# A change to a kernel

A Trainium2 kernel in raw Bass. Each change is traced through the code before it is run; then its result is given, and at the end why.

## The inputs

From the reference program:

~~~python
D_MODEL = 1024
BATCH = 1
SEQ = 128
DEPTH = 2
DEC_BATCH = 1
DEC_SEQ = 1024
PAST_LEN = 128
GRID_W = 64
N_MIXERS = 2
N_HYENA = (DEPTH + 1) // 2
N_SSD = DEPTH // 2
RMS_EPS = 1e-6
HY_SHORT_W = 3
HY_EMB = 33
HY_BANDS = (HY_EMB - 1) // 2
HY_HIDDEN = 64
HY_SHORT_DECAY_FRAC = 0.3
HY_LONG_DECAY_FRAC = 1.5
HY_DECAY_TARGET = 1e-2
HY_MAX_DECAY = math.log(HY_DECAY_TARGET) / HY_SHORT_DECAY_FRAC
HY_MIN_DECAY = math.log(HY_DECAY_TARGET) / HY_LONG_DECAY_FRAC
SSD_D_INNER = 2 * D_MODEL
SSD_HEAD_DIM = 64
SSD_HEADS = SSD_D_INNER // SSD_HEAD_DIM
SSD_GROUPS = 4
SSD_STATE = 128
SSD_CONV_W = 5
SSD_CHUNK = 128
SSD_XBC = SSD_D_INNER + 2 * SSD_GROUPS * SSD_STATE
SSD_IN = SSD_D_INNER + SSD_XBC + 2 * SSD_HEADS
N_EXPERTS = 16
EXPERT_FF = 1024
EC_FACTOR = 2
kernel_name = 'hybrid_hyena_ssd_expert_choice_dit_step'
~~~

The reference program's inputs, by name, type and shape:

~~~text
x_prompt: float32 [1, 128, 1024]
x_sample: float32 [1, 1024, 1024]
state_ssd: float32 [1, 1, 2, 32, 64, 128]
c: float32 [1, 1024]
c_ctx: float32 [1024]
norm_g: float32 [2, 2, 1024]
ada_w: float32 [2, 1024, 6144]
ada_b: float32 [2, 6144]
hy_in_w: float32 [1, 1024, 3072]
hy_in_b: float32 [1, 3072]
hy_short_w: float32 [1, 3, 3072]
hy_short_b: float32 [1, 3072]
hy_f_w1: float32 [1, 33, 64]
hy_f_b1: float32 [1, 64]
hy_f_w2: float32 [1, 64, 64]
hy_f_b2: float32 [1, 64]
hy_f_w3: float32 [1, 64, 2048]
hy_f_freq: float32 [1, 64]
hy_f_bias: float32 [1, 1024]
hy_out_w: float32 [1, 1024, 1024]
ssd_in_w: float32 [1, 1024, 5184]
ssd_conv_w: float32 [1, 5, 3072]
ssd_conv_b: float32 [1, 3072]
ssd_dt_bias: float32 [1, 2, 32]
ssd_A_log: float32 [1, 2, 32]
ssd_D: float32 [1, 32]
ssd_norm_g: float32 [1, 2048]
ssd_out_w: float32 [1, 2048, 1024]
moe_router: float32 [2, 1024, 16]
moe_w_gate: float32 [2, 16, 1024, 1024]
moe_w_up: float32 [2, 16, 1024, 1024]
moe_w_down: float32 [2, 16, 1024, 1024]
final_norm_g: float32 [1024]
~~~

## The kernel

This version passes the check below. Parts that the changes do not touch are left out, as marked.

~~~python
from contextlib import ExitStack
import numpy as np
import concourse.bass as bass
from concourse import mybir
F32 = mybir.dt.float32
F32R = mybir.dt.float32r
U32 = mybir.dt.uint32
ALU = mybir.AluOpType
ACT = mybir.ActivationFunctionType
AX = mybir.AxisListType
P = 128
D = 1024
KD = D // P
TILES = 9
CTX_ROWS = 128
LAT = 1024
TOK = CTX_ROWS + LAT
CTX, LATENT = 0, 1
EPS = 1e-6
HALF = 512
# ... lines 21 to 23 left out
HEADS = 32
# ... lines 25 to 31 left out
CAP_CTX = 2 * CTX_ROWS // EXPERTS
SLOTS = CAP_LAT + CAP_CTX
GAPPED = TOK + 2
# ... lines 35 to 44 stand in the diff
def third(h, k, piece):
    return h[:, k, piece * THIRD:(piece + 1) * THIRD]
class Chain:
    def __init__(self, eng, sem, base=0):
        self.eng, self.sem, self.base, self.n = eng, sem, base, 0
    def step(self, ins):
        ins.then_inc(self.sem, 1)
        self.n += 1
        return self.base + self.n
    def link(self, ins):
        self.eng.wait_ge(self.sem, self.step(ins))
class Mem:
    def __init__(self, nc, ctx, prefix=""):
        self.nc, self.ctx, self.prefix, self.sems = nc, ctx, prefix, []
        ctx.callback(self.clear)
# ... lines 60 to 62 left out
    def sb(self, name, shape, dt=F32):
        return self.ctx.enter_context(self.nc.sbuf_tensor(self.prefix + name, shape, dt))
    def psum(self, name="banks"):
        return self.ctx.enter_context(self.nc.psum_tensor(self.prefix + name, [P, 8, HALF], F32))
    def sem(self, name):
        sem = self.nc.alloc_semaphore(name=self.prefix + name)
        self.sems.append(sem)
        return sem
ADA_SLOTS = 4
ADA_K = KD // ADA_SLOTS
FRONT_PIECES = 4
F_ROW = 16
COND_PAD = 32
class Modulation:
# ... lines 77 to 95 stand in the diff
        eng.wait_ge(self.s_acc, ADA_SLOTS * (n + 1))
def row_blocks(a):
    return a.rearrange("(n j w) -> j n w", j=4, w=P)
def phase_front(nc, io, keep):
    mod = keep["modulation"]
    rows = mod.rows
    with ExitStack() as ctx:
        m = Mem(nc, ctx, "front_")
        RING = 3
# ... lines 105 to 107 left out
        filt = keep["filter_net"]
        filt.weights(m)
        HF = 3
        w, split = keep["hy_w"], keep["hy_split"]
        s_wh, s_wl = keep["s_hy_lead"], keep["s_hy_rest"]
# ... lines 113 to 116 left out
        hf = m.sb("h", [P, HF, KD, P])
        st = m.sb("stats", [P, 2, 3])
        pb = keep["first_banks"]
# ... lines 120 to 127 left out
        s_dve = m.sem("dve")
# ... lines 129 to 140 left out
        s_ea = m.sem("evicted_act")
        s_ed = m.sem("evicted_dve")
        s_hi = m.sem("leading_ready")
# ... lines 144 to 149 stand in the diff
        def args(t, k):
            c = CTX if t == 0 else LATENT
            return keep["gain1"][:, 0, c, k:k + 1], keep["shift1"][:, 0, c, k:k + 1]
        with nc.Block() as block:
            @block.sync
            def _(sp):
                sp.dma_start(cond_rows[0:8, :], io["c_ctx"].rearrange("(k p) -> k p", p=P)).then_inc(s_c, 16)
                sp.dma_start(cond_rows[8:16, :], io["c"][0].rearrange("(k p) -> k p", p=P)).then_inc(s_c, 16)
# ... lines 158 to 164 stand in the diff
                        sp.wait_ge(s_xn, t - RING + 1)
                    sp.dma_start(xr[:, b, :], src(t)).then_inc(s_x[b], 16)
                    if t:
# ... lines 168 to 175 stand in the diff
                for n, name in enumerate(("hy_f_b1", "hy_f_b2", "hy_f_freq")):
                    for half in range(2):
# ... lines 178 to 183 left out
            def _(act):
# ... lines 185 to 197 left out
                def tile_evict(t):
                    act.wait_ge(s_xt, t + 1)
                    if t == 0:
# ... lines 201 to 215 stand in the diff
                for c in range(2):
                    act.activation(cond_t[:, :, c], pb[:, 0, 8 * c:8 * c + 8], ACT.Silu).then_inc(s_silu, 1)
# ... lines 218 to 222 left out
                filt.sine(act, 0)
                tile_stats(0)
                for t in range(TILES + 2):
                    if t + 1 < TILES:
                        tile_stats(t + 1)
                    if 1 <= t <= TILES:
# ... lines 229 to 240 stand in the diff
                pe.wait_ge(s_silu, 2)
                mod.product(pe, 0, pb[:, PIECE_BANK[0], 0:P])
                pe.wait_ge(s_stage, 16 * (len(keep["param_rows"]) + 6))
# ... lines 244 to 251 stand in the diff
                pe.wait_ge(s_row, FRONT_PIECES)
# ... lines 253 to 270 stand in the diff
                dve.memset(cond_t[:, :, :], 0.0).then_inc(s_pad, 1)
                dve.memset(rows[:, :, :], 0.0).then_inc(s_rows0, 1)
                ch.link(dve.memset(keep["eps"][:, :], EPS))
                dve.memset(st[:, :, :], 0.0).then_inc(s_pad, 1)
                def piece(n):
                    mod.finished(dve, n)
# ... lines 277 to 290 left out
                    dve.tensor_scalar(xn[:, b, :], xr[:, t % RING, :], st[:, b, 2:3], None, ALU.mult).then_inc(s_xn, 1)
                def tile_evict(t):
# ... lines 293 to 301 stand in the diff
                    dve.tensor_tensor(h_lo[:, :, t * P:(t + 1) * P], hf[:, t % HF, :, :],
                                      h_hi[:, :, t * P:(t + 1) * P].bitcast(F32), ALU.subtract).then_inc(s_lo, 1)
                dve.wait_ge(s_bias, 64)
                piece(0)
                dve.wait_ge(s_tr, 4)
# ... lines 307 to 314 stand in the diff
                for h in range(2):
                    dve.tensor_copy(keep["d_skip"][h * HEAD:(h + 1) * HEAD, :], d_all[h * HEAD:(h + 1) * HEAD, 0, h::2])
                tile_position(1)
                dve.wait_ge(s_mt, 1)
                turned = pb[:, MOD_BANK, :].rearrange("p (n j w) -> p n j w", n=FRONT_PIECES, j=4)
                for c in range(2):
                    modulation_columns(dve, keep, 0, c, slice(0, KD), turned[:, 0:2, :, c], turned[:, 2:4, :, c], s_gain)
                dve.wait_ge(s_gain, 4)
                for t in range(TILES + 3):
# ... lines 324 to 326 left out
                        tile_scale(t)
                    if t >= 3:
# ... lines 329 to 339 stand in the diff
    if scale is not None:
        gains = keep["prm"][:, 3, layer * KD + ks.start:layer * KD + ks.stop]
        dve.scalar_tensor_tensor(keep["gain1"][:, layer, c, ks].rearrange("p (n j) -> p n j", j=4), scale, 1.0,
                                 gains.rearrange("p (n j) -> p n j", j=4), ALU.add, ALU.mult).then_inc(s_gain, 1)
def phase_norm(nc, io, keep, layer):
    x_rows = io["x_dram"].rearrange("(t p) d -> t p d", p=P)
    with ExitStack() as ctx:
        m = Mem(nc, ctx, f"norm{layer}_")
        RING = 4
# ... lines 349 to 351 left out
        hf = m.sb("h", [P, 2, KD, P])
        st = m.sb("stats", [P, 2, 3])
        pb = m.psum()
# ... lines 355 to 360 left out
        s_ea = m.sem("evicted_act")
        s_ed = m.sem("evicted_dve")
        s_hi = m.sem("leading_ready")
        s_lo = m.sem("trailing_ready")
# ... lines 365 to 368 left out
        with nc.Block() as block:
# ... lines 370 to 378 left out
            def _(act):
# ... lines 380 to 390 left out
                def tile_evict(t):
                    act.wait_ge(s_tr, t + 1)
                    if t >= 2:
                        act.wait_ge(s_lo, t - 1)
                    for k in range(0, 4):
                        gain, shift = args(t, k)
                        act.activation(hf[:, t % 2, k, :], pb[:, 2 * (t % 2) + k // 4, (k % 4) * P:(k % 4 + 1) * P],
                                       ACT.Identity, bias=shift, scale=gain).then_inc(s_ea, 1)
                def tile_lead(t):
                    act.wait_ge(s_ea, 4 * t + 4)
                    act.wait_ge(s_ed, 4 * t + 4)
                    act.activation(h_hi[:, :, t * P:(t + 1) * P], hf[:, t % 2, :, :], ACT.Copy).then_inc(s_hi, 1)
# ... lines 403 to 411 left out
            def _(pe):
                for t in range(TILES):
                    pe.wait_ge(s_xn, t + 1)
                    if t >= 2:
                        pe.wait_ge(s_ea, 4 * (t - 1))
                        pe.wait_ge(s_ed, 4 * (t - 1))
# ... lines 418 to 422 left out
            def _(dve):
# ... lines 424 to 431 left out
                def tile_evict(t):
                    dve.wait_ge(s_tr, t + 1)
                    if t >= 2:
                        dve.wait_ge(s_lo, t - 1)
                    for k in range(4, KD):
                        gain, shift = args(t, k)
                        dve.tensor_scalar(hf[:, t % 2, k, :], pb[:, 2 * (t % 2) + k // 4, (k % 4) * P:(k % 4 + 1) * P],
                                          gain, shift, ALU.mult, ALU.add).then_inc(s_ed, 1)
                def tile_rest(t):
                    dve.wait_ge(s_hi, t + 1)
                    dve.tensor_tensor(h_lo[:, :, t * P:(t + 1) * P], hf[:, t % 2, :, :],
                                      h_hi[:, :, t * P:(t + 1) * P].bitcast(F32), ALU.subtract).then_inc(s_lo, 1)
# ... lines 444 to 452 left out
def hyena_weights(sp, io, keep, q):
    win = io["hy_in_w"][0].rearrange("(k p) (s j c) -> p k s j c", p=P, s=3, c=P)
    sp.dma_start(keep["hy_w"][:, q % 3, :, :], win[:, :, HY_PARTS[q % 3], q // 3, :]).then_inc(keep["s_hy_w"][q % 3], 16)
def phase_hyena_in(nc, io, keep):
    mod = keep["modulation"]
    rows = mod.rows
    with ExitStack() as ctx:
        m = Mem(nc, ctx, "hyin_")
        w = keep["hy_w"]
        split = keep["hy_split"]
        filt = keep["filter_net"]
# ... lines 464 to 469 left out
        pb = keep["first_banks"]
        s_hi, s_lo = keep["s_hy_lead"], keep["s_hy_rest"]
        s_mm = m.sem("projected")
# ... lines 473 to 476 left out
        s_dve = m.sem("dve")
# ... lines 478 to 487 left out
        prm = keep["prm"]
# ... lines 489 to 492 left out
        def bank(q):
# ... lines 494 to 505 left out
        with nc.Block() as block:
            @block.sync
            def _(sp):
# ... lines 509 to 511 left out
                def vectors(layer):
                    at = 12 * layer
                    sp.wait_ge(s_row, 12 * (layer + 1) - FRONT_PIECES)
# ... lines 515 to 519 left out
                for q in range(HY_TILES):
                    if q + 3 < HY_TILES:
                        sp.wait_ge(s_lo, q + 1)
                        hyena_weights(sp, io, keep, q + 3)
                    if q + 1 < LAST:
                        mod.load(sp, q + 1 + FRONT_PIECES)
# ... lines 526 to 529 left out
                mod.finished(sp, 23)
# ... lines 531 to 534 left out
                sp.wait_ge(s_ur, HY_TILES)
                store_u(sp, LAST_BLOCK, keep["s_last_stored"])
            @block.tensor
# ... lines 538 to 551 stand in the diff
                        pe.transpose(turned_out(q), rows[:, 12 + n, :], keep["ident"][:, :])
                def turn(blk, gos):
                    b = blk % 2
# ... lines 555 to 563 left out
                for q in range(HY_TILES):
                    project(q)
                    turn_piece(q)
                    if q < LAST:
                        mod.product(pe, q + FRONT_PIECES, piece_out(q))
# ... lines 569 to 574 left out
            def _(act):
                def evict(q):
# ... lines 577 to 579 left out
                    else:
                        act.wait_ge(s_mm, q + 1)
# ... lines 582 to 588 left out
                    act.activation(pad[:, pd, THIRD + 3:GAPPED + 1].rearrange("p (a c) -> p a c", c=THIRD),
                                   pb[:, bank(q) + 1:bank(q) + 3, 0:THIRD], ACT.Identity, bias=bias).then_inc(s_ev, 1)
                    act.wait_ge(s_ev, q + 1)
                    act.activation(mid[:, pd, :], pad[:, pd, 1:1 + GAPPED], ACT.Identity,
                                   bias=prm[:, 2, 96 + part * 8 + blk:97 + part * 8 + blk],
                                   scale=prm[:, 2, 24 + part * 8 + blk:25 + part * 8 + blk]).then_inc(s_mid, 1)
                def lead(q):
                    act.wait_ge(keep["s_hy_w"][q % 3], 16 * (q // 3 + 1))
                    if q >= 2:
                        act.wait_ge(s_lo, q - 1)
                        act.wait_ge(s_mm, q - 1)
                    act.activation(split[:, q % 2, 0, :, :], w[:, q % 3, :, :], ACT.Copy).then_inc(s_hi, 1)
                def evict_u(blk, gos):
                    b = blk % 2
                    for go in gos:
# ... lines 604 to 607 left out
                        act.activation(u_rows[:, b, tiles[0]:tiles[1], :],
                                       pb[:, 6 + go % 2, 0:(tiles[1] - tiles[0]) * P].rearrange("p (a c) -> p a c", c=P),
                                       ACT.Copy).then_inc(s_ur, 1)
# ... lines 611 to 623 left out
            def _(dve):
                def rest(q):
                    dve.wait_ge(s_hi, q + 1)
                    dve.tensor_tensor(split[:, q % 2, 1, :, :], w[:, q % 3, :, :],
                                      split[:, q % 2, 0, :, :].bitcast(F32), ALU.subtract).then_inc(s_lo, 1)
                def piece(q):
# ... lines 630 to 632 left out
                    if turned is not None:
                        ks = slice(4 * (turned % 2), 4 * (turned % 2) + 4)
                        cols = turned_out(q).rearrange("p (n j w) -> p n j w", n=1, j=4)
                        for c in range(2):
                            modulation_columns(dve, keep, 1, c, ks, cols[:, :, :, c] if turned < 2 else None,
                                               cols[:, :, :, c] if turned >= 2 else None, s_gain)
                    dve.tensor_tensor(rows[:, n, :], piece_out(q), rows[:, n, :], ALU.add).then_inc(s_row, 1)
                def a_rows(layer):
                    if layer == 0:
                        dve.wait_ge(s_gin, 64)
                    dve.wait_ge(s_row, 12 * layer + 10 - FRONT_PIECES)
                    at = slice(12 * layer + 8, 12 * layer + 10)
                    dve.scalar_tensor_tensor(rows[:, at, :], rows[:, at, :], 1.0, rows[:, 2 * layer:2 * layer + 2, :],
                                             ALU.add, ALU.mult).then_inc(s_ar, 2)
                for b in range(2):
                    for at in (0, CTX_ROWS + 1, GAPPED + 1):
# ... lines 649 to 655 stand in the diff
                    if q < LAST:
                        piece(q)
                    for layer in range(2):
                        if q == 12 * layer + 10 - FRONT_PIECES:
                            a_rows(layer)
                    dve.wait_ge(s_mid, q + 1)
                    first = prm[:, 2, part * 8 + blk:part * 8 + blk + 1]
                    last = prm[:, 2, 48 + part * 8 + blk:49 + part * 8 + blk]
                    ch.link(dve.scalar_tensor_tensor(mid[:, pd, :], pad[:, pd, 0:GAPPED], first, mid[:, pd, :],
# ... lines 665 to 667 left out
                    dve.scalar_tensor_tensor(out[:, n, :], pad[:, pd, 2:2 + GAPPED], last, mid[:, pd, :],
# ... lines 669 to 686 left out
TAPS = 2 * LAT + 2 * CTX_ROWS
TAP_TILES = TAPS // P
FOLD = TAPS // 2
ROUND = 1.5 * 2.0 ** 23
TWO_PI_HI = 6.28125
TWO_PI_LO = float(2 * np.pi - 6.28125)
PI_IN = 3.1415925
# ... lines 694 to 711 stand in the diff
        self.w1 = m.sb("f_w1", [HY_EMB, HY_HID])
        self.w2 = m.sb("f_w2", [P, HY_HID])
    def load(self, eng):
        io, s_in = self.io, self.s_in
        eng.dma_start(self.z[:, :], io["zfeat"]).then_inc(s_in, 16)
        eng.dma_start(self.w1[:, :], io["hy_f_w1"][0]).then_inc(s_in, 16)
        for half in range(2):
            at = slice(half * HY_HID, (half + 1) * HY_HID)
            eng.dma_start(self.w2[at, :], io["hy_f_w2"][0]).then_inc(s_in, 16)
    def products(self, pe, pb, layer):
        pe.wait_ge(self.s_in, 64)
        if layer:
            pe.wait_ge(self.s_sin, 1)
        for n in range(self.PIECES):
            for half in range(2):
                at = slice(half * HY_HID, (half + 1) * HY_HID)
                cols = n * self.WIDTH
                if layer:
# ... lines 730 to 751 stand in the diff
        ch.link(dve.scalar_tensor_tensor(arg[:, :], turns[:, :], -TWO_PI_LO, arg[:, :], ALU.mult, ALU.add))
        dve.tensor_scalar(arg[:, :], arg[:, :], PI_IN, -PI_IN, ALU.min, ALU.max).then_inc(self.s_arg, 1)
# ... lines 754 to 767 left out
CONV_TILES = (("transforms", [P, FWD_SIZE]), ("window", [P, 2, HALF]), ("u", [P, TILES, HALF]),
# ... lines 769 to 774 left out
def conv_filter_half(sp, io, keep, h):
    at = slice(h * HALF, (h + 1) * HALF)
# ... lines 777 to 779 left out
    for back in range(2):
        sp.dma_start(w3[back * HY_HID:(back + 1) * HY_HID, :],
                     io["hy_f_w3"][0][:, back * D + h * HALF:back * D + (h + 1) * HALF]).then_inc(s_half, 16)
# ... lines 783 to 786 left out
def phase_long_conv(nc, io, keep):
    with ExitStack() as ctx:
        m = Mem(nc, ctx, "conv_")
        with ExitStack() as rounded:
            rates, win_r, ut_r, taps_r, z_r, kf_ctx_r = [
                rounded.enter_context(nc.sbuf_tensor("conv_rounded_" + name, shape, F32R)) for name, shape in CONV_TILES]
# ... lines 793 to 810 left out
        pb = m.psum()
# ... lines 812 to 822 left out
        s_dve = m.sem("dve")
# ... lines 824 to 834 left out
        filt = keep["filt"]
# ... lines 836 to 842 left out
        with nc.Block() as block:
            @block.sync
            def _(sp):
                for h in range(2):
# ... lines 847 to 850 left out
                    sp.dma_start(ut[:, :, :], io["u_dram"][:, :, h * HALF:(h + 1) * HALF]).then_inc(s_u, 16)
# ... lines 852 to 874 left out
            def _(pe):
# ... lines 876 to 883 left out
                def transform(order, leading, trailing, ctx_parts, ready, counter, free, h):
                    for at, blk in enumerate(order):
# ... lines 886 to 888 left out
                        for part in (RE, IM):
# ... lines 890 to 893 left out
                            else:
                                group, half = 2 + (blk - 2) // 2, blk % 2
                                own, other = (0, 1) if part == RE else (1, 0)
                                for which, table in ((own, 0), (other, 1 + part)):
                                    src = 2 * (group - 1) + which
# ... lines 899 to 1014 left out
            def _(dve):
                tt_ = dve.tensor_tensor
                with dve.Fori(0, 2) as h:
# ... lines 1018 to 1128 left out
                    for ct in range(CT_HALF):
                        v = vs[ct % 2]
                        dve.wait_ge(s_ve, h * CT_HALF + (ct + 1))
                        def piece(n, k=1):
# ... lines 1133 to 1169 left out
class Router:
    COLS = 32
    BATCHES = ((0, 5), (5, TILES))
    def __init__(self, m, io, keep, layer, pb, turn_bank, part_bank, small_bank):
        self.io, self.keep, self.layer = io, keep, layer
        self.turned = pb[:, turn_bank:turn_bank + 2, :]
        self.part = pb[:, part_bank, 0:P]
        self.logit = pb[:, small_bank, 0:EXPERTS]
        self.aff_t = pb[0:EXPERTS, small_bank, :]
        self.h_rows = io["h_dram"].rearrange("(t p) d -> t p d", p=P)
        self.hr = m.sb("h_rows", [P, 2, D])
        self.ht = m.sb("h_turned", [P, KD, P])
        self.vec = m.sb("vec", [P, 2, 2, D])
        self.wr = m.sb("router", [P, KD, self.COLS])
        self.adder = m.sb("adder", [P, EXPERTS])
        self.parts = m.sb("parts", [P, P])
        self.st = m.sb("stats", [P, 2, 3])
        self.top = m.sb("top", [P, 3, TILES])
        self.lg = m.sb("logits", [P, TILES, EXPERTS])
        self.ex = m.sb("ex", [P, TILES, EXPERTS])
        self.junk = m.sb("junk", [P, D])
        self.s_wr = m.sem("router_in")
        self.s_pad = m.sem("router_padded")
        self.s_add = m.sem("adder_ready")
        self.s_vec = m.sem("vectors_in")
        self.s_sq = m.sem("squared")
        self.s_rt = m.sem("root")
        self.s_dve = m.sem("router_dve")
        self.s_h = m.sem("h_ready")
        self.s_hs = [m.sem(f"h_stored{b}") for b in range(2)]
        self.s_tr = m.sem("h_transposed")
        self.s_ht = m.sem("ht_ready")
        self.s_pt = m.sem("partial_logits")
        self.s_pk = m.sem("parts_kept")
        self.s_lg = m.sem("logits")
        self.s_lk = m.sem("logits_kept")
        self.s_sh = m.sem("logits_less_max")
        self.s_ex = m.sem("exp_ready")
        self.s_af = m.sem("affinities")
        self.s_at = m.sem("affinity_transposed")
        self.s_ct = m.sem("affinity_kept")
    def load(self, sp):
        io, layer = self.io, self.layer
        sp.wait_ge(self.s_pad, 1)
        sp.dma_start(self.wr[:, :, 0:EXPERTS], io["moe_router"][layer].rearrange("(k p) e -> p k e", p=P)).then_inc(self.s_wr, 16)
        for c in range(2):
            for n, which in enumerate((V_A2, V_B2)):
                sp.dma_start(self.vec[:, c, n, :], io["vec_dram"][layer, c, which:which + 1, :].partition_broadcast(P)
                             ).then_inc(self.s_vec, 16)
# ... lines 1219 to 1323 left out
def phase_hyena_out(nc, io, keep):
    x_rows = io["x_dram"].rearrange("(t p) d -> t p d", p=P)
    with ExitStack() as ctx:
# ... lines 1327 to 1336 left out
        pb = m.psum()
# ... lines 1338 to 1344 left out
        s_lo = m.sem("trailing_ready")
        s_x = [m.sem(f"x_in{b}") for b in range(3)]
        s_mm = m.sem("projected")
# ... lines 1348 to 1358 left out
        with nc.Block() as block:
# ... lines 1360 to 1391 left out
            def _(act):
# ... lines 1393 to 1398 left out
                for half in range(2):
                    act.wait_ge(s_w[half], 16)
                    for piece in range(W_PIECES):
                        ks, cols = weight_piece(half, piece)
# ... lines 1403 to 1429 left out
            def _(pe):
                def project(t, half):
                    if half == 0:
                        pe.wait_ge(s_lo, lead_count(t))
                        if t >= 2:
                            pe.wait_ge(s_t, t - 1)
                    for k in range(KD):
                        if t == 0 and half and k % 2 == 0:
                            pe.wait_ge(s_lo, piece_count(1, k // 2))
                        for a, b in ((0, 0), (1, 0), (0, 1)):
                            ins = pe.matmul(pb[:, 2 * (t % 2) + half, :], g_parts[:, t % 2, a, k, :],
                                            w_parts[:, b, k, half * HALF:(half + 1) * HALF],
                                            start=(k == 0 and a + b == 0), stop=(k == KD - 1 and b == 1))
                    if half:
                        ins.then_inc(s_mm, 1)
# ... lines 1445 to 1460 left out
            def _(dve):
                ch = Chain(dve, router.s_dve)
                def rest_of_weights(half):
                    for piece in range(W_PIECES):
                        ks, cols = weight_piece(half, piece)
# ... lines 1466 to 1513 left out
PIECES = 6
def expert_piece(io, layer, j, expert):
    name, half = (("moe_w_gate", 0), ("moe_w_up", 0), ("moe_w_gate", 1), ("moe_w_up", 1),
                  ("moe_w_down", 0), ("moe_w_down", 1))[j]
    return io[name][layer].rearrange("e (k p) n -> p e k n", p=P)[:, expert, :, half * HALF:(half + 1) * HALF]
class Choice:
    def __init__(self, m, keep, pb):
        SEG = 64 + EXPERTS
        self.keep, self.pb = keep, pb
        self.vals = m.sb("vals", [SEG, CAP_LAT])
        self.idx = m.sb("idx", [SEG, CAP_LAT], U32)
        self.idxf = m.sb("idxf", [SEG, CAP_LAT])
        self.late = m.sb("late_half", [EXPERTS, 2, CAP_LAT])
        self.early = m.sb("early_wins", [EXPERTS, CAP_LAT])
        self.ctx_top = m.sb("ctx_top", [EXPERTS, 2, CAP_CTX])
        self.four = m.sb("ctx_slots_four_times", [EXPERTS, 2, 4, 32])
        self.s_top = m.sem("slots_chosen")
        self.s_it = m.sem("slots_transposed")
    def turn(self, pe):
        pb, keep, vals, idxf, four = self.pb, self.keep, self.vals, self.idxf, self.four
# ... lines 1534 to 1543 left out
        late, early, ctx_top, four = self.late, self.early, self.ctx_top, self.four
# ... lines 1545 to 1567 left out
        keep, pb = self.keep, self.pb
# ... lines 1569 to 1581 left out
        pb = m.psum()
        choice = Choice(m, keep, pb)
        s_dve = m.sem("dve")
# ... lines 1585 to 1619 left out
        pb = m.psum()
# ... lines 1621 to 1628 left out
        s_dve = m.sem("dve")
# ... lines 1630 to 1831 left out
        pb = m.psum()
        ring = keep["ring"]
# ... lines 1834 to 1843 left out
        s_wh = m.sem("down_leading")
        s_wl = m.sem("down_trailing")
# ... lines 1846 to 2003 left out
        keep["ring"] = m.sb("ring", [P, PIECES, KD, HALF])
# ... lines 2005 to 2044 left out
    at = z_tile_of(q) * P if x is None else INNER + x * P
# ... lines 2046 to 2060 left out
GH = HEADS // GROUPS
# ... lines 2062 to 2068 left out
def phase_ssd_in(nc, io, keep):
    with ExitStack() as ctx:
        m = Mem(nc, ctx, "ssdin_")
        w, wdt, hcol = keep["ssd_w"], keep["ssd_wdt"], keep["ssd_hcol"]
        split = m.sb("w_split", [P, 2, 2, KD, P], F32R)
# ... lines 2074 to 2084 left out
        pb = m.psum()
        s_w, s_wdt = keep["s_ssd_w"], keep["s_ssd_wdt"]
        s_hi = m.sem("w_leading")
        s_lo = m.sem("w_trailing")
        s_dts = m.sem("dt_weights_split")
        s_mm = m.sem("projected")
# ... lines 2091 to 2093 left out
        s_dve = m.sem("dve")
# ... lines 2095 to 2112 left out
        prm, rates, tri, ident = keep["prm"], keep["rates"], keep["tri"], keep["ident"]
# ... lines 2114 to 2149 left out
        with nc.Block() as block:
# ... lines 2151 to 2178 left out
                def load(q):
                    if q < TILES_IN:
                        sp.wait_ge(s_lo, q - SSD_RING + 1)
                        ssd_weight(sp, io, keep, q)
# ... lines 2183 to 2207 left out
            def _(pe):
                def project(q, half):
                    if half == 0:
                        pe.wait_ge(s_lo, q + 1)
                        if q >= 2:
                            pe.wait_ge(s_ev, q - 1)
                    ins = product3(pe, lambda piece: pb[:, bank(q) + piece, 0:THIRD],
                                   (split[:, q % 2, 0, :, :], split[:, q % 2, 1, :, :]), lambda w_, k: w_[:, k, :],
                                   keep["h_parts"], third, range(4 * half, 4 * half + 4))
                    if half == 1:
                        ins.then_inc(s_mm, 1)
# ... lines 2219 to 2613 left out
def phase_scan(nc, io, keep):
    x_rows = io["x_dram"].rearrange("(t p) d -> t p d", p=P)
    N = TILES * GROUPS
    RING = 3
    with ExitStack() as ctx:
# ... lines 2619 to 2637 left out
        pb = m.psum()
# ... lines 2639 to 2641 left out
        s_in = [m.sem(f"group_in{b}") for b in range(RING)]
# ... lines 2643 to 2667 left out
        rates, ident, tri, prm = keep["rates"], keep["ident"], keep["tri"], keep["prm"]
# ... lines 2669 to 2676 left out
        with nc.Block() as block:
            @block.sync
            def _(sp):
                def load(n):
                    t, g, r = n // GROUPS, n % GROUPS, n % RING
                    if n >= RING:
                        sp.wait_ge(s_zg, n - RING + 1)
                    src = bass.AP(io["row_dram"].tensor, (t * 2 * HEADS + g * GH) * P, [[0, P], [HEADS * P, 2], [1, GH * P]])
                    sp.dma_start(cum[:, r, :, :, :].rearrange("p d h l -> p d (h l)"), src).then_inc(s_cum[r], 16)
                    sp.dma_start(xbc[:, r, :, :], io["xbc_dram"][t, :, g, :, :]).then_inc(s_in[r], 16)
                    sp.dma_start(xg[:, r, :], io["xrow_dram"][t, :, g * GW:(g + 1) * GW]).then_inc(s_in[r], 16)
                    if t:
                        sp.dma_start(sg[:, r, :, :], io["s_dram"][t, :, g, :, :]).then_inc(s_in[r], 16)
                    sp.dma_start(zg[:, r, :, :], io["z_dram"][t, :, 4 * g:4 * g + 4, :]).then_inc(s_in[r], 16)
# ... lines 2691 to 2714 left out
            def _(pe):
# ... lines 2716 to 2721 left out
                def project(n):
                    t, g = n // GROUPS, n % GROUPS
                    pe.wait_ge(s_zg, n + 1)
                    if t == 0:
                        pe.wait_ge(s_gw, 4 * (g + 1))
                    if t >= 2 and g == 0:
                        pe.wait_ge(s_pe, t - 1)
                    for half in range(2):
                        for j in range(4):
                            k = 4 * g + j
                            ins = pe.matmul(pb[:, out_bank(t) + half, :], yc[:, n % RING, j, :], w[:, k, half * HALF:(half + 1) * HALF],
                                            start=(k == 0), stop=(k == Z_TILES - 1))
                    ins.then_inc(s_pj, 1)
# ... lines 2735 to 2769 left out
            def _(act):
# ... lines 2771 to 2775 left out
                def decays(n):
# ... lines 2777 to 2780 left out
                    for h in range(GH):
                        col = g * GH + h
# ... lines 2783 to 2811 left out
            def _(dve):
                def exponents(n):
# ... lines 2814 to 2817 left out
                    for h in range(GH):
                        col = HEADS + g * GH + h
# ... lines 2820 to 2945 left out
def build(nc, io):
    with ExitStack() as ctx:
        m = Mem(nc, ctx)
        tri = m.sb("tri", [P, 5, P])
        keep = {
# ... lines 2951 to 2954 left out
            "prm": m.sb("prm", [P, 4, 120]),
# ... lines 2956 to 2958 left out
            "s_const": ctx.enter_context(nc.semaphore("const_in")),
# ... lines 2960 to 2975 left out
        early = Mem(nc, hyena, "hyena_")
        with nc.sbuf_tensor("hyena_rounded_work", [P, KD * D], F32R) as rounded:
            keep["hyena_work_r"] = rounded
        keep["hyena_work"] = early.sb("work", [P, KD * D])
        keep["hyout_w"] = keep["hyena_work"][:, :].rearrange("p (k n) -> p k n", k=KD)
        keep["s_g_stored"] = early.sem("g_stored")
        keep["s_hyout_w"] = [early.sem(f"hyout_w_in{half}") for half in range(2)]
        until_conv = ctx.enter_context(ExitStack())
        early = Mem(nc, until_conv, "early_")
        keep["filt"] = early.sb("filt", [P, FOLD])
        keep["negt"] = early.sb("negt", [P, TAP_TILES])
        ring = early.sb("ring", [P, ADA_SLOTS, ADA_K, HALF])
        keep["s_last_stored"] = early.sem("last_block_stored")
        keep["s_negt"], keep["s_conv_half"] = early.sem("times_in"), early.sem("filter_half_in")
        rows8 = ring[:, :, :, :].rearrange("p a b c -> p (a b) c")
        keep["conv_early"] = (rows8[:, 0, :], rows8[:, 1, :], rows8[0:1, 3, :], rows8[:, 4:8, :])
        with ExitStack() as inner:
            early = Mem(nc, inner, "hyin_early_")
            keep["modulation"] = Modulation(io, keep, ring, early.sb("mod_rows", [P, 24, P]),
                                            [early.sem(f"ada_in{u}") for u in range(ADA_SLOTS)], early.sem("ada_summed"))
            keep["hy_w"] = early.sb("hyena_w", [P, 3, KD, P])
# ... lines 2997 to 3006 stand in the diff
            phase_hyena_in(nc, io, keep)
        phase_long_conv(nc, io, keep)
# ... lines 3009 to 3012 left out
        with ExitStack() as ssd:
            keep["rates"] = ssd.enter_context(nc.sbuf_tensor("rates", [P, TILES, 5, 2 * HEADS], F32))
            with ExitStack() as inner:
                keep["h_parts"] = [inner.enter_context(nc.sbuf_tensor(f"h1_{part}", [P, KD, TOK], F32R))
                                   for part in ("leading", "trailing")]
                early = Mem(nc, inner, "ssd_")
                keep["ssd_w"] = early.sb("w", [P, SSD_RING, KD, P])
                keep["ssd_wdt"] = early.sb("wdt", [P, KD, 2 * HEADS])
                keep["ssd_hcol"] = early.sb("head_columns", [2 * HEADS, 3])
                keep["s_ssd_w"] = [early.sem(f"w_in{b}") for b in range(SSD_RING)]
                keep["s_ssd_wdt"] = early.sem("dt_weights_in")
# ... lines 3024 to 3038 left out
        at = np.concatenate([np.arange(n), n - np.arange(n)])
        at[n] = 0
# ... lines 3041 to 3092 left out
    io = {n[3:]: nc.dram_tensor(n, a.shape, F32, kind="ExternalInput").ap() for n, a in arrays.items()}
# ... lines 3094 to 3100 left out
    arrays, io = lay_out(nc, inputs)
# ... lines 3102 to 3104 left out
~~~

## The check

Each version is built for the chip and then run in the instruction-level simulator with its race detector on. The run must end, and the outputs must be finite and agree with the reference within bounds. A version can fail by a data race, a semaphore race, a deadlock, NaN or inf, wrong values, a read of memory that it has not written, or a refusal by the build. The simulator fills memory that was never written with NaN and refuses most reads of bytes that still belong to an earlier tile.

## Change 1, to the kernel above

~~~diff
--- before.py
+++ after.py
@@ -35,10 +35,10 @@
 LAT_AT = CTX_ROWS + 2
 THIRD = TOK // 3
 V_G1, V_A2, V_B2, V_G2 = range(4)
-def product3(pe, out, w, w_at, h, h_k, ks=range(KD)):
+def product3(pe, out, w, w_at, h, h_k, ks=range(KD), pieces=range(3)):
     for k in ks:
         for a, b in ((0, 0), (0, 1), (1, 0)):
-            for piece in range(3):
+            for piece in pieces:
                 ins = pe.matmul(out(piece), w_at(w[a], k), h_k(h[b], k, piece),
                                 start=(k == 0 and a == 0 and b == 0), stop=(k == KD - 1 and a == 1))
     return ins
@@ -77,19 +77,29 @@
     def __init__(self, io, keep, ring, rows, s_in, s_acc):
         self.keep, self.ring, self.rows, self.s_in, self.s_acc = keep, ring, rows, s_in, s_acc
         self.ada = io["ada_w"].rearrange("l (u k p) n -> p l u k n", p=P, u=ADA_SLOTS)
+    def load_ahead(self, sp, n):
+        at, half = n * HALF, ADA_SLOTS // 2
+        for v in range(2):
+            us = slice(v * half, (v + 1) * half)
+            sp.dma_start(self.ahead[:, n - 1, us, :, :], self.ada[:, 0, us, :, at:at + HALF]).then_inc(self.s_ahead[n - 1][v], 16)
     def load(self, sp, n):
         layer, at = n // 12, n % 12 * HALF
         for u in range(ADA_SLOTS):
             if n:
-                sp.wait_ge(self.s_acc, ADA_SLOTS * (n - 1) + u + 1)
+                sp.wait_ge(self.s_acc, (ADA_SLOTS * (n - 1) if n > FRONT_PIECES else 0) + u + 1)
             sp.dma_start(self.ring[:, u, :, :], self.ada[:, layer, u, :, at:at + HALF]).then_inc(self.s_in[u], 16)
     def product(self, pe, n, out):
+        ahead = 1 <= n < FRONT_PIECES
+        ring = self.ahead[:, n - 1, :, :, :] if ahead else self.ring
         for u in range(ADA_SLOTS):
-            pe.wait_ge(self.s_in[u], 16 * (n + 1))
+            if not ahead:
+                pe.wait_ge(self.s_in[u], 16 * (n - FRONT_PIECES + 2 if n else 1))
+            elif u % 2 == 0:
+                pe.wait_ge(self.s_ahead[n - 1][u // 2], 16)
             for k in range(ADA_K):
                 for j in range(4):
                     ins = pe.matmul(out[32 * j:32 * j + 32, :], self.keep["cond_t"][:, u * ADA_K + k, :],
-                                    self.ring[:, u, k, j * P:(j + 1) * P],
+                                    ring[:, u, k, j * P:(j + 1) * P],
                                     start=(u == 0 and k == 0), stop=(u == ADA_SLOTS - 1 and k == ADA_K - 1))
             ins.then_inc(self.s_acc, 1)
     def finished(self, eng, n):
@@ -144,6 +154,9 @@
         s_lo = m.sem("trailing_ready")
         h_hi, h_lo = keep["h_parts"]
         PIECE_BANK = (3, 4, 3, 4)
+        WEIGHTS_BEHIND = (2, 3)
+        ACT_K = 5
+        THIRDS_BEHIND = {5: ((0, 0),), 6: ((1, 0),), 8: ((0, 1), (1, 1))}
         PARAM_BANK, MOD_BANK = 7, 4
         def src(t):
             return io["x_prompt"][0] if t == 0 else io["x_sample"][0, (t - 1) * P:t * P, :]
@@ -158,7 +171,7 @@
                 filt.load(sp)
                 mod.load(sp, 0)
                 for n in range(1, FRONT_PIECES):
-                    mod.load(sp, n)
+                    mod.load_ahead(sp, n)
                 for t in range(TILES):
                     b = t % RING
                     if t >= RING:
@@ -168,8 +181,9 @@
                         if t >= 3:
                             sp.wait_ge(s_add, t - 2)
                         sp.dma_start(pos[:, t % 2, :], io["pos"][(t - 1) * P:t * P, :]).then_inc(s_pos[t % 2], 16)
-                for q in range(3):
-                    hyena_weights(sp, io, keep, q)
+                    if t in WEIGHTS_BEHIND:
+                        hyena_weights(sp, io, keep, t - WEIGHTS_BEHIND[0])
+                hyena_weights(sp, io, keep, 2)
                 mod.load(sp, FRONT_PIECES)
             @block.gpsimd
             def _(pool):
@@ -201,15 +215,15 @@
                         act.wait_ge(s_gain, 4)
                     if t >= HF:
                         act.wait_ge(s_lo, t - HF + 1)
-                    for k in range(0, 4):
+                    for k in range(0, ACT_K):
                         gain, shift = args(t, k)
-                        act.activation(hf[:, t % HF, k, :], pb[:, 2 * (t % 2) + k // 4, (k % 4) * P:(k % 4 + 1) * P],
+                        act.activation(hf[:, t % HF, k, :], pb[:, 6 + k // 4, (k % 4) * P:(k % 4 + 1) * P],
                                        ACT.Identity, bias=shift, scale=gain).then_inc(s_ea, 1)
                 def tile_lead(t):
                     if t == 0:
                         act.wait_ge(filt.s_mm, 2)
-                    act.wait_ge(s_ea, 4 * t + 4)
-                    act.wait_ge(s_ed, 4 * t + 4)
+                    act.wait_ge(s_ea, ACT_K * (t + 1))
+                    act.wait_ge(s_ed, (KD - ACT_K) * (t + 1))
                     act.activation(h_hi[:, :, t * P:(t + 1) * P], hf[:, t % HF, :, :], ACT.Copy).then_inc(s_hi, 1)
                 act.wait_ge(s_ct, 1)
                 act.wait_ge(s_pad, 2)
@@ -229,12 +243,18 @@
                         tile_evict(t - 1)
                     if t >= 2:
                         tile_lead(t - 2)
-                    if t == TILES:
-                        for q in range(2):
-                            act.wait_ge(keep["s_hy_w"][q], 16)
-                            act.activation(split[:, q, 0, :, :], w[:, q, :, :], ACT.Copy).then_inc(s_wh, 1)
+                    if t in WEIGHTS_BEHIND:
+                        q = t - WEIGHTS_BEHIND[0]
+                        act.wait_ge(keep["s_hy_w"][q], 16)
+                        act.activation(split[:, q, 0, :, :], w[:, q, :, :], ACT.Copy).then_inc(s_wh, 1)
             @block.tensor
             def _(pe):
+                def project(q, piece):
+                    pe.wait_ge(s_wl, q + 1)
+                    pe.wait_ge(s_lo, 3 * piece + 3)
+                    product3(pe, lambda piece: pb[:, 3 * q + piece, 0:THIRD],
+                             (split[:, q, 0, :, :], split[:, q, 1, :, :]), lambda w_, k: w_[:, k, :],
+                             keep["h_parts"], third, pieces=(piece,))
                 pe.wait_ge(keep["s_const"], 16)
                 pe.wait_ge(s_c, 32)
                 pe.transpose(pb[:, 0, 0:16], cond_rows[:, :], keep["ident"][0:16, 0:16]).then_inc(s_ct, 1)
@@ -244,8 +264,8 @@
                 for n, cnt in enumerate(keep["param_counts"]):
                     pe.transpose(pb[:, PARAM_BANK, n * P:n * P + cnt], stage[0:cnt, n, :],
                                  keep["ident"][0:cnt, 0:cnt]).then_inc(s_tr, 1)
+                filt.products(pe, pb, 0)
                 mod.product(pe, 1, pb[:, PIECE_BANK[1], 0:P])
-                filt.products(pe, pb, 0)
                 for n in range(2, FRONT_PIECES):
                     pe.wait_ge(s_row, n - 1)
                     mod.product(pe, n, pb[:, PIECE_BANK[n], 0:P])
@@ -253,18 +273,20 @@
                 for n in range(FRONT_PIECES):
                     ins = pe.transpose(pb[:, MOD_BANK, n * P:(n + 1) * P], rows[:, n, :], keep["ident"][:, :])
                 ins.then_inc(s_mt, 1)
+                filt.products(pe, pb, 1)
                 pe.wait_ge(s_done, 4)
-                filt.products(pe, pb, 1)
-                pe.wait_ge(filt.s_arg, 1)
                 for t in range(TILES):
                     pe.wait_ge(s_xn, t + 1)
-                    if t >= 2:
-                        pe.wait_ge(s_ea, 4 * (t - 1))
-                        pe.wait_ge(s_ed, 4 * (t - 1))
+                    if t:
+                        pe.wait_ge(s_ea, ACT_K * t)
+                        pe.wait_ge(s_ed, (KD - ACT_K) * t)
                     for k in range(KD):
-                        ins = pe.transpose(pb[:, 2 * (t % 2) + k // 4, (k % 4) * P:(k % 4 + 1) * P],
+                        ins = pe.transpose(pb[:, 6 + k // 4, (k % 4) * P:(k % 4 + 1) * P],
                                            xn[:, t % 2, k * P:(k + 1) * P], keep["ident"][:, :])
                     ins.then_inc(s_xt, 1)
+                    if t in THIRDS_BEHIND:
+                        for q, piece in THIRDS_BEHIND[t]:
+                            project(q, piece)
             @block.vector
             def _(dve):
                 ch = Chain(dve, s_dve)
@@ -293,9 +315,9 @@
                     dve.wait_ge(s_xt, t + 1)
                     if t >= HF:
                         dve.wait_ge(s_lo, t - HF + 1)
-                    for k in range(4, KD):
+                    for k in range(ACT_K, KD):
                         gain, shift = args(t, k)
-                        dve.tensor_scalar(hf[:, t % HF, k, :], pb[:, 2 * (t % 2) + k // 4, (k % 4) * P:(k % 4 + 1) * P],
+                        dve.tensor_scalar(hf[:, t % HF, k, :], pb[:, 6 + k // 4, (k % 4) * P:(k % 4 + 1) * P],
                                           gain, shift, ALU.mult, ALU.add).then_inc(s_ed, 1)
                 def tile_rest(t):
                     dve.wait_ge(s_hi, t + 1)
@@ -307,8 +329,8 @@
                 for n, cnt in enumerate(keep["param_counts"]):
                     dve.tensor_copy(keep["prm"][:, n, 0:cnt], pb[:, PARAM_BANK, n * P:n * P + cnt]).then_inc(s_done, 1)
                 dve.wait_ge(s_done, 4)
+                filt.angles(dve, pb, 0)
                 piece(1)
-                filt.angles(dve, pb, 0)
                 piece(2)
                 piece(3)
                 dve.wait_ge(s_d, 16)
@@ -329,11 +351,13 @@
                         tile_rest(t - 3)
                     if 1 <= t <= TILES:
                         tile_evict(t - 1)
-                    if t == TILES:
-                        for q in range(2):
-                            dve.wait_ge(s_wh, q + 1)
-                            dve.tensor_tensor(split[:, q, 1, :, :], w[:, q, :, :], split[:, q, 0, :, :].bitcast(F32),
-                                              ALU.subtract).then_inc(s_wl, 1)
+                    if t - 1 in WEIGHTS_BEHIND:
+                        q = t - 1 - WEIGHTS_BEHIND[0]
+                        dve.wait_ge(s_wh, q + 1)
+                        dve.tensor_tensor(split[:, q, 1, :, :], w[:, q, :, :], split[:, q, 0, :, :].bitcast(F32),
+                                          ALU.subtract).then_inc(s_wl, 1)
+                    if t == 0:
+                        filt.first_angle(dve, pb, 1)
 def modulation_columns(dve, keep, layer, c, ks, shift, scale, s_gain):
     if shift is not None:
         dve.tensor_copy(keep["shift1"][:, layer, c, ks].rearrange("p (n j) -> p n j", j=4), shift).then_inc(s_gain, 1)
@@ -538,14 +562,12 @@
             def _(pe):
                 def project(q):
                     pe.wait_ge(s_lo, q + 1)
-                    if q == 1:
-                        pe.wait_ge(filt.s_arg, 2)
                     if q >= 2:
                         pe.wait_ge(s_ev, q - 1)
                         pe.wait_ge(s_row, min(q - 1, LAST))
                     product3(pe, lambda piece: pb[:, bank(q) + piece, 0:THIRD],
                              (split[:, q % 2, 0, :, :], split[:, q % 2, 1, :, :]), lambda w_, k: w_[:, k, :],
-                             keep["h_parts"], third).then_inc(s_mm, 1)
+                             keep["h_parts"], third, pieces=(2,) if q < 2 else range(3)).then_inc(s_mm, 1)
                 def turn_piece(q):
                     n = turned_piece(q)
                     if n is not None:
@@ -649,7 +671,7 @@
                         w_ = 2 if at == CTX_ROWS + 1 else 1
                         dve.memset(pad[:, b, at:at + w_], 0.0).then_inc(s_zero, 1)
                 ch = Chain(dve, s_dve)
-                filt.angles(dve, pb, 1)
+                filt.other_angles(dve, 1)
                 for q in range(HY_TILES):
                     blk, n = q // 3, q % 3
                     part, pd = HY_PARTS[n], q % 2
@@ -694,18 +716,19 @@
 class Filter:
     PIECES = 3
     WIDTH = FOLD // PIECES
-    BANK = (0, 5)
-    def __init__(self, nc, m, io, filt, prm, columns, later):
+    def __init__(self, nc, m, io, filt, prm, columns, later, mod):
         self.io, self.filt, self.col = io, filt, columns
         self.bias, self.freq = [prm[:, 3, F_ROW + n:F_ROW + n + 1] for n in range(2)], prm[:, 3, F_ROW + 2:F_ROW + 3]
         with ExitStack() as until_lead:
             self.z, arg, turns = [until_lead.enter_context(nc.sbuf_tensor("filter_" + name, shape, F32)) for name, shape in
                                   (("clock", [HY_EMB, TAPS]), ("angle", [P, FOLD]), ("turns", [P, FOLD]))]
-        self.arg, self.turns = (arg, later[:, 0:FOLD]), (turns, later[:, FOLD:2 * FOLD])
+            mod.ahead = until_lead.enter_context(nc.sbuf_tensor("pieces_ahead", [P, FRONT_PIECES - 1, ADA_SLOTS, ADA_K, HALF], F32))
+        self.arg, self.turns = (arg, filt), (turns, later)
         self.h1 = turns
         self.s_in = m.sem("filter_in")
         self.s_mm = m.sem("filter_layer")
         self.s_dve = m.sem("filter_dve")
+        self.s_first = m.sem("angle_summed")
         self.s_arg = m.sem("angle_ready")
         self.s_sin = m.sem("sine_ready")
     def weights(self, m):
@@ -730,22 +753,29 @@
                     w, src = self.w2[at, :], self.h1[at, cols:cols + self.WIDTH]
                 else:
                     w, src = self.w1[:, :], self.z[:, half * FOLD + cols:half * FOLD + cols + self.WIDTH]
-                ins = pe.matmul(pb[at, self.BANK[layer] + n, 0:self.WIDTH], w, src, start=True, stop=True)
+                ins = pe.matmul(pb[at, n, 0:self.WIDTH], w, src, start=True, stop=True)
         ins.then_inc(self.s_mm, 1)
     def sine(self, act, layer):
         act.wait_ge(self.s_arg, layer + 1)
         act.activation((self.h1, self.filt)[layer][:, :], self.arg[layer][:, :], ACT.Sin).then_inc(self.s_sin, 1)
     def angles(self, dve, pb, layer):
-        ch = Chain(dve, self.s_dve, layer * 7)
-        arg, turns, col = self.arg[layer], self.turns[layer], self.col
+        self.first_angle(dve, pb, layer)
+        self.other_angles(dve, layer)
+    def first_angle(self, dve, pb, layer):
+        ch = Chain(dve, self.s_dve)
+        arg, col = self.arg[layer], self.col
         if layer == 0:
             for n in range(2):
                 ch.link(dve.tensor_tensor(col[:, n:n + 1], self.bias[n], self.freq, ALU.mult))
         else:
             dve.wait_ge(self.s_sin, 1)
         dve.wait_ge(self.s_mm, layer + 1)
-        ch.link(dve.tensor_scalar(arg[:, :].rearrange("p (a c) -> p a c", c=self.WIDTH), pb[:, self.BANK[layer]:self.BANK[layer] + self.PIECES, 0:self.WIDTH],
-                                  self.freq, col[:, layer:1 + layer], ALU.mult, ALU.add))
+        dve.tensor_scalar(arg[:, :].rearrange("p (a c) -> p a c", c=self.WIDTH), pb[:, 0:self.PIECES, 0:self.WIDTH],
+                          self.freq, col[:, layer:1 + layer], ALU.mult, ALU.add).then_inc(self.s_first, 1)
+    def other_angles(self, dve, layer):
+        ch = Chain(dve, self.s_dve, 2 + 4 * layer)
+        arg, turns = self.arg[layer], self.turns[layer]
+        dve.wait_ge(self.s_first, layer + 1)
         ch.link(dve.tensor_scalar(turns[:, :], arg[:, :], 1 / (2 * np.pi), ROUND, ALU.mult, ALU.add))
         ch.link(dve.tensor_scalar(turns[:, :], turns[:, :], ROUND, None, ALU.subtract))
         ch.link(dve.scalar_tensor_tensor(arg[:, :], turns[:, :], -TWO_PI_HI, arg[:, :], ALU.mult, ALU.add))
@@ -2997,10 +3027,11 @@
             keep["s_hy_w"] = [early.sem(f"hyena_w_in{b}") for b in range(3)]
             keep["hy_split"] = early.sb("w_split", [P, 2, 2, KD, P], F32R)
             keep["s_hy_lead"], keep["s_hy_rest"] = early.sem("w_leading"), early.sem("w_trailing")
-            later = keep["hyena_work"][:, 5 * GAPPED:5 * GAPPED + 2 * FOLD]
+            later = keep["hyena_work"][:, 5 * GAPPED:5 * GAPPED + FOLD]
+            keep["modulation"].s_ahead = [[early.sem(f"piece{n}_in{v}") for v in range(2)] for n in range(1, FRONT_PIECES)]
             keep["first_banks"] = early.psum()
             columns = early.sb("filter_columns", [P, 2])
-            keep["filter_net"] = Filter(nc, early, io, keep["filt"], keep["prm"], columns, later)
+            keep["filter_net"] = Filter(nc, early, io, keep["filt"], keep["prm"], columns, later, keep["modulation"])
             keep["h_parts"] = [inner.enter_context(nc.sbuf_tensor(f"h0_{part}", [P, KD, TOK], F32R))
                                for part in ("leading", "trailing")]
             phase_front(nc, io, keep)
~~~

### Trace

1. The hunks in order.
- `product3` gains `pieces`.
- `Modulation`: new `load_ahead` into `ahead`, counted on `s_ahead`; new `s_acc` and `s_in` wait values; `product` reads `ahead` for n = 1..3.
- Constants `WEIGHTS_BEHIND`, `ACT_K = 5`, `THIRDS_BEHIND`.
- SP: `load_ahead`; `hyena_weights` 0 and 1 move to t = 2, 3.
- ACT `tile_evict`: k = 0..4 from banks 6, 7; `s_ea`, `s_ed` counts; weight split at t = 2, 3.
- PE: new `project` into banks `3*q+piece`; filter layer 0 ahead of piece 1; layer 1 ahead of the `s_done` wait; `filt.s_arg` wait removed; transposes into banks 6, 7.
- DVE: `tile_evict` k = 5..7 from bank 7; angles reordered; weight rest at t = 3, 4; `first_angle` of layer 1 at t = 0.
- `phase_hyena_in`: `s_arg` wait removed; `pieces=(2,)` for q < 2; `other_angles`.
- `Filter`: both layers in banks 0..2; `ahead` allocated under `until_lead`; `arg[1]` is `filt`; `s_first`; chain base.
- `build`: shorter `later`, `s_ahead`.

2. Ring counts. `load(0)` brings each `s_in[u]` to 16, `load(4)` to 32. `product(0)` waits 16; `product(4)` waits 16·(4−4+2) = 32; `product(23)` waits 16·21, and the loads 0, 4..23 number 21. `load(4)` waits `s_acc` ≥ u+1, the last ring reader being product 0. `load(5)` waits 16+u+1, which is product 4's slot u. Each `s_ahead[n-1][v]` carries one DMA covering slots 2v, 2v+1, and the wait at u = 0 and u = 2 is for the full 16. The counts agree.

3. Space and aliasing of `ahead`. It is 3·4·2·512·4 = 49152 bytes, beside clock 9216, angle 4608 and turns 4608: 67584 in all. These are freed when `until_lead` closes. `h_parts` follows, each [P, 8, 1152] at 36864 bytes, 73728 together. If placement reuses the freed range, `ahead` lies inside `h_hi` and `h_lo` and the peak barely grows. Is `ahead` overwritten while read? `tile_lead(0)` waits `filt.s_mm` ≥ 2, and layer 1's matmuls are issued after product 3. The Trainium skill, PSUM page, states that matmuls start and complete in program order, so all reads of `ahead` are finished. `h_lo` writes wait `s_hi`, which follows. The allocator's placement is not printed.

4. Banks 6 and 7 in the tile loop. PE tile t writes k = 0..3 to bank 6 and k = 4..7 to bank 7, since `6 + k // 4`. For t = 1 it waits `s_ea` ≥ 5 and `s_ed` ≥ 3, for t = 8 `s_ea` ≥ 40 and `s_ed` ≥ 24: every eviction of tile t−1. For t = 0 bank 7 is `PARAM_BANK`, and `pe.wait_ge(s_done, 4)` still stands before the loop. The PE side is guarded.

5. Readers of bank 7. With `ACT_K = 5`, ACT runs `range(0, 5)`. At k = 4 it reads `pb[:, 6 + 1, 0:128]`, bank 7, all 128 partitions. DVE runs `range(5, 8)` and reads bank 7 at columns 128:256, 256:384, 384:512, also all 128 partitions. In the passing version the cut lay at k = 4, the bank boundary, so ACT held one bank and DVE the other.

Does any wait order ACT's k = 4 read against DVE's three reads of the same tile? ACT's `tile_evict(t)` waits `s_xt` ≥ t+1, `s_gain` ≥ 4 at t = 0, and `s_lo` ≥ t−2 for t ≥ 3. DVE's waits `s_xt` ≥ t+1 and the same `s_lo` value. For t = 0, DVE's earlier waits include those on `s_gain`, `s_sin`, `s_mm` and the statistics; none of its earlier waits is tied to `s_ea`. For t = 4, DVE evicts in loop trip 5 after `tile_rest(2)`, which waits `s_hi` ≥ 3, the lead of tile 2. ACT issues `tile_lead(2)` in trip 4, before `tile_evict(4)` in trip 5, so that orders nothing about tile 4. For t = 8 the offset is the same. On the ACT side `s_ed` is awaited only in `tile_lead`, after the eviction. Both engines are released by one `s_xt` increment.

The Trainium skill, PSUM page, states that two different engines on one bank and quadrant collide even when both only read and even at disjoint columns, and that the guard goes by bank, not address. The finding: an unordered ACT read and DVE read of bank 7 on each of the nine tiles.

6. `project` in the front. After t = 5, (0,0) writes bank 0, waiting `s_wl` ≥ 1 and `s_lo` ≥ 3 (tokens 0..383 are tiles 0..2). After t = 6, (1,0) writes bank 3. After t = 8, (0,1) and (1,1) write banks 1 and 4 with `s_lo` ≥ 6. Banks 0..2 were last read by `first_angle(1)` at the end of DVE trip 0. `tile_rest(0)` comes three trips later on DVE, behind many semaphore waits but with no printed wait on `s_first`. That leaves a possible second report, later than tile 0. Banks 3 and 4 were read by `piece`, closed by PE's `s_row` wait, and bank 4 by `modulation_columns`, ahead of the DVE instructions that PE's `s_xn` and `s_lo` waits count. Each piece owns a bank, with `start` on its first matmul, so no group clears another's written bits.

7. Deadlock. `s_lo` ≥ 3 needs `tile_rest(2)` in DVE trip 5, which precedes `tile_evict(4)` and needs only tiles up to 3 or 4 transposed. `s_lo` ≥ 6 comes in trip 8. ACT trip 2 waits for weights issued after SP's t = 2 loads, which have no wait for t < 3. ACT trip 3 waits for weights behind `s_xn` ≥ 1 and `s_add` ≥ 1, both produced early on DVE. DVE trip 0 ends on `s_mm` ≥ 2, which needs `s_sin` ≥ 1, from `sine(0)` before ACT's loop. No cycle appears; the lines of `tile_position` are left out.

8. Filter banks. Layer 0 writes bank 0, where the Silu read the turned conditioning; `pe.wait_ge(s_silu, 2)` precedes it. Layer 1 rewrites banks 0..2 after `s_sin` ≥ 1, which follows `s_arg` ≥ 1 and hence `first_angle(0)`. The chain takes two links in `first_angle(0)`, then base 2 with four links reaches 6, and layer 1 starts at base 6. `arg[1]` is `filt`, written by `first_angle(1)` before `other_angles` reads it under `s_first` ≥ 2; the sine then runs in place.

9. `phase_hyena_in`. For q = 0, 1 only piece 2 is computed, into `bank(q) + 2`, expected to be banks 2 and 5. The body of `bank` is left out. `first_banks` is kept across both phases, so the earlier thirds remain. The removed `s_arg` wait guarded banks 5..7 against the old layer-1 read, which no longer exists.

10. Weighing. The counts, the waits on PE and the accumulation groups close. The shared read of bank 7 in step 5 has no ordering on any schedule and arises at tile 0. The reuse of bank 0 in step 6 is only possible and comes later. Space is unsettled but appears absorbed by aliasing. The forecast is a PSUM bank conflict between ACT's k = 4 eviction and DVE's k = 5..7 evictions, reported as a data race.

Verdict before the run: it fails with a data race (chance of passing: 17 in 100).

### Result

The version failed with a data race.

~~~text
PsumBankConflict: PSUM bank conflict (core 0): Activation READ(hyin_early_banks) and the earlier DVE READ(hyin_early_banks) both use PSUM bank 7, partitions 0-31, and nothing orders them: the earlier instruction is DVE instruction #36 and engine Activation is only synchronized with DVE instructions through #31.
Prior Instruction I-738 : DVE TensorScalarPtr out=[dt.float32@front_h_set+896:[[3072, 128], [1, 128]]] in=[dt.float32@hyin_early_banks_set+3968:[[4096, 128], [1, 128]], dt.float32@gain1_set+7:[[32, 128], [1, 1]], dt.float32@shift1_set+7:[[32, 128], [1, 1]]] op0=AluOpType.mult reverse0=False op1=AluOpType.add reverse1=False apply_transpose=False is_tensor_scalar_addr=False is_scalar_tensor_tensor=False is_tensor_tensor_scan=False negate_second_output=False  update:S[front_evicted_dve]++1
Current Instruction I-175 : ACT Activation out=[dt.float32@front_h_set+512:[[3072, 128], [1, 128]]] in=[dt.float32@hyin_early_banks_set+3584:[[4096, 128], [1, 128]], dt.float32@shift1_set+4:[[32, 128], [1, 1]], dt.float32@gain1_set+4:[[32, 128], [1, 1]], 0] func=ActivationFunctionType.Identity  update:S[front_evicted_act]++1
~~~

## Trying a fix

Step 5 found this. I-175 reads offset 3584 = 7·512 (ACT, k = 4); I-738 reads 3968 = 7·512 + 384 (DVE, k = 7); column +7 in `CTX` means tile 0. `ACT_K = 5` set it off. Cutting at the bank boundary gives each engine one bank, without another wait.

~~~diff
--- before.py
+++ after.py
@@ -156,5 +156,5 @@
         PIECE_BANK = (3, 4, 3, 4)
         WEIGHTS_BEHIND = (2, 3)
-        ACT_K = 5
+        ACT_K = 4
         THIRDS_BEHIND = {5: ((0, 0),), 6: ((1, 0),), 8: ((0, 1), (1, 1))}
         PARAM_BANK, MOD_BANK = 7, 4
~~~

With four blocks each, ACT reads only bank 6 and DVE only bank 7. The loops and the `s_ea` and `s_ed` waits all use `ACT_K`, so the counts become 4 and 4, and tile 8 waits for 32 of each. No storage is added. A hidden fault could remain in the placement of `ahead` under `h_parts` or in the left-out `bank`; `s_lo` follows `first_angle(1)` in DVE order, so the bank 0 reuse looks ordered. Chance of passing: 83 in 100.

The patched version passed the check.

The run confirms that a cut at k = 4 clears the report; it was not run on a chip. The patch cures the fault: bank 6 is left to ACT and bank 7 to DVE, with no wait added. It gives up the change's uneven share of the eviction, five blocks on ACT and three on DVE. The banks in the tile loop, the thirds in the front and the filter stay. `phase_norm` already cuts at the bank boundary, so nothing needs mending there.

## Why change 1 failed

The rule is in the Trainium skill, PSUM page: two engines may not access one bank and quadrant at the same time, reads included, whatever the columns. Before the change the cut at k = 4 fell on the bank boundary, so each engine had its own bank. A chip would be harmed where the two reads overlap in time: that page reports a collision error and wrong data for overlapping ScalarE and VectorE reads.

The trace in hindsight. Step 5 decided it: the pair it placed in one bank is the pair reported.

Step 3 left the placement of `ahead` open. The patched version keeps that allocation and passed, so the check found no fault in it, though the addresses are still not printed. Step 6 named a possible second fault, bank 0 rewritten by `project` after `first_angle`. Its wait `s_lo` ≥ 3 counts `tile_rest(2)`, which comes after `first_angle(1)` on the same DVE queue, so the read is ordered first; the patched version keeps those lines and drew no report. Step 7 rested on the left-out `tile_position`, step 9 on the left-out `bank`; both stand unchanged in the patched version.

To carry over. When a change moves the point at which ScalarE and VectorE split the eviction of a PSUM tile, compute the bank of each index on both sides of the cut. If two engines access one bank in the same 32-partition quadrant, to read or to write, look for a wait that orders them, since disjoint columns do not help.
